# A change to a kernel

A Trainium2 kernel in raw Bass. Each change is traced through the code before it is run; then its result is given, and at the end why.

## The inputs

From the reference program:

~~~python
D_MODEL = 1024
BATCH = 1
SEQ = 1024
DEPTH = 1
N_MEM = 256
RET_HEADS = 4
RET_DV = D_MODEL // 2 // RET_HEADS
RET_DK = RET_DV // 2
RET_QK_W = RET_HEADS * RET_DK
RET_V_W = RET_HEADS * RET_DV
DIFF_HEADS = 4
DIFF_DH = D_MODEL // 2 // DIFF_HEADS // 2
DIFF_DV = 2 * DIFF_DH
DIFF_QK_W = DIFF_HEADS * 2 * DIFF_DH
DIFF_V_W = DIFF_HEADS * DIFF_DV
MIX_W = RET_V_W + DIFF_V_W
IN_COLS = 2 * RET_QK_W + 2 * RET_V_W + 2 * DIFF_QK_W + DIFF_V_W
XATTN_HEADS = 4
XATTN_DH = D_MODEL // XATTN_HEADS
D_FF = ((8 * D_MODEL // 3 + 127) // 128) * 128
RET_CHUNK = 128
Q_BLOCK = 128
ROPE_BASE = 10000.0
EPS = 1e-6
CHUNK = 64
N_MIXERS = 2
N_POOL_LAYERS = (DEPTH + N_MIXERS - 1) // N_MIXERS
N_GLA_LAYERS = DEPTH // N_MIXERS
POOL_WIDTH = D_MODEL
POOL_WINDOWS = (2, 4, 8, 16)
POOL_GROUPS = len(POOL_WINDOWS)
POOL_GROUP_DIM = POOL_WIDTH // POOL_GROUPS
GLA_HEADS = 4
GLA_KEY_WIDTH = D_MODEL // 2
GLA_VALUE_WIDTH = D_MODEL
GLA_HEAD_K = GLA_KEY_WIDTH // GLA_HEADS
def setup_inputs(seed=0):
    out = dict(first_inputs(seed))
    for name, value in second_inputs(seed + 1).items():
        if name != "x":
            out[name + "_2"] = value
    return out
def setup_inputs(seed=0):
    import zlib
    import numpy as np
    out = dict(_drawn_inputs(seed))
    spreads = {}
    factors = {'ffn1_norm': 4.518,
     'ret_out_norm': 7.858,
     'diff_lq1': 7.277,
     'diff_lk1': 8.0,
     'diff_out_norm': 5.625,
     'xattn_norm': 8.0,
     'mem_norm': 8.0,
     'ffn2_norm': 7.998,
     'norm_w_2': 4.281,
     'pool_group_b_2': 5.313,
     'final_norm_w_2': 7.99,
     'diff_lq2': 8.0,
     'diff_lk2': 8.0}
    for name, (base, spread) in spreads.items():
        noise = np.random.default_rng([zlib.crc32(name.encode()), seed]).standard_normal(out[name].shape)
        drawn = base * np.exp(spread * noise) if base else spread * noise
        out[name] = __import__('jax').numpy.asarray(drawn.astype(out[name].dtype))
    for name, factor in factors.items():
        out[name] = (out[name] * factor).astype(out[name].dtype)
    return out
~~~

## The kernel

This version passes the check below. Parts that the changes do not touch are left out, as marked.

~~~python
from contextlib import ExitStack
import numpy as np
import concourse.bass as bass
from concourse import mybir
ALU = mybir.AluOpType
ACT = mybir.ActivationFunctionType
AX = mybir.AxisListType
F32 = mybir.dt.float32
F32R = mybir.dt.float32r
P = 128
S = 1024
D = 1024
KT = D // P
TT = S // P
# ... lines 15 to 17 left out
M = 256
MT = M // P
H = 4
EPS = 1e-6
LAMBDA_INIT = 0.2
DIFF_SCALE = 0.125
XATTN_SCALE = 0.0625
# ... lines 25 to 27 left out
C_ID, C_MASK, C_ONES, C_DECAY, C_ZETA, C_XI, C_XI2, C_GCH, C_INV, C_COLS = (
# ... lines 29 to 52 left out
def plan():
    at, n, u = {}, 0, 0
# ... lines 55 to 68 left out
        at[name] = (n, u)
# ... lines 70 to 73 left out
def build(nc, a, consts, rot, spill, out):
    at = plan()
    N = {k: v[0] for k, v in at.items()}
    U = {k: v[1] for k, v in at.items()}
    UNITS = U["end"]
    R_XT, R_FFN1, R_WOUT, R_WO, R_FFN2 = 0, 8, 16, 24, 32
    with ExitStack() as ctx:
        sem = lambda name: ctx.enter_context(nc.semaphore(name))
# ... lines 82 to 86 left out
        def over(name, shape, dt, offset):
            return nc.alloc_sbuf_tensor_at(name, shape, dt, offset=offset)
        K1 = 1024
        a_xt = base[0]
        xt = here("xt", [P, KT, S])
        a_r0 = base[0]
# ... lines 93 to 97 left out
        PAD = 16
        t1, t2, t3 = (here(f"t{i}", [P, PAD + S]) for i in (1, 2, 3))
        T1, T2, T3 = (t[:, PAD:PAD + S] for t in (t1, t2, t3))
        a_acc = base[0]
        acc, rstd, acc2, rfin = here("acc", [P, S]), here("rstd", [P, S]), here("acc2", [P, S]), here("rfin", [P, S])
        cst = here("cst", [P, C_COLS])
# ... lines 104 to 109 left out
        ident, ones = cst[:, C_ID:C_ID + P], cst[:, C_ONES:C_ONES + P]
        xin = over("xin", [P, TT, D], F32, a_r1)
        grow = over("grow", [P, P], F32, a_r1 + 32 * K1)
        lrow = over("lrow", [P, 4, 64], F32, a_r1 + 33 * K1)
        pa = over("pa", [P, 16, S], F32, a_r1)
        pb = over("pb", [P, 8, S], F32, a_xt)
        pa_f, pb_f = pa[:].rearrange("p t n -> p (t n)"), pb[:].rearrange("p t n -> p (t n)")
# ... lines 117 to 137 stand in the diff
        turned, raw_out = acc2, rfin
        e = ((T1, T2), (acc[:], rstd[:]))
        memh, meml, kxh, kxl = (over(nm, [P, KT, M], F32R, a_r0 + 8 * K1 * i) for i, nm in enumerate(("memh", "meml", "kxh", "kxl")))
        vxh, vxl = (over(nm, [P, MT, D], F32R, w0 + 8 * K1 * i) for i, nm in enumerate(("vxh", "vxl")))
        vf = over("vf", [P, KT, M], F32, a_acc + 8 * K1)
        memr = over("memr", [P, MT, D], F32, a_acc + 8 * K1)
        qsh, qsl = (over(nm, [P, 2, KT, P], F32R, w0 + 16 * K1 + 8 * K1 * i) for i, nm in enumerate(("qsh", "qsl")))
        pxh, pxl = (over(nm, [P, 2, KT, P], F32R, a_r0 + 8 * K1 * i) for i, nm in enumerate(("pxh", "pxl")))
        ex = (T1, T2)
        outrow = (T1, T2)
        fgain, frow = acc, acc2
        ps = ctx.enter_context(nc.psum_tensor("ps", [P, 4, S], F32))
        bank = lambda b: ps[:, b // 2, (b % 2) * 512:(b % 2) * 512 + 512]
        s_cst, s_vec, s_lrow, s_x, s_rot, s_mem, s_frow = map(sem, ("s_cst", "s_vec", "s_lrow", "s_x", "s_rot", "s_mem", "s_frow"))
        s_raw = [sem("s_raw0"), sem("s_raw1")]
        s_whi, s_wlo = sem("s_whi"), sem("s_wlo")
        s_mm, s_evac = sem("s_mm"), sem("s_evac")
        s_stat, s_ms = sem("s_stat"), sem("s_ms")
        s_setup_act, s_setup_dve, s_lam = sem("s_setup_act"), sem("s_setup_dve"), sem("s_lam")
        s_sqrt, s_rstd, s_sq2, s_acc2 = map(sem, ("s_sqrt", "s_rstd", "s_sq2", "s_acc2"))
        s_ahi, s_alo, s_sq, s_acc = sem("s_ahi"), sem("s_alo"), sem("s_sq"), sem("s_acc")
        s_silu, s_h, s_hhi, s_hlo = sem("s_silu"), sem("s_h"), sem("s_hhi"), sem("s_hlo")
        s_spill, s_reload = sem("s_spill"), sem("s_reload")
        s_dve, s_pool = sem("s_dve"), sem("s_pool")
        s_out = [sem("s_out0"), sem("s_out1")]
        (s_sg, s_rotd, s_qkh, s_qkl, s_vtr, s_ktr, s_vh, s_vl, s_kz, s_kzh, s_kzl, s_inner, s_inf, s_inh,
         s_inl, s_kv, s_r, s_rh, s_rl, s_o, s_rsq, s_rms, s_rroot, s_on, s_ytr, s_y) = map(sem, (
             "s_sg", "s_rotd", "s_qkh", "s_qkl", "s_vtr", "s_ktr", "s_vh", "s_vl", "s_kz", "s_kzh", "s_kzl",
             "s_inner", "s_inf", "s_inh", "s_inl", "s_kv", "s_r", "s_rh", "s_rl", "s_o", "s_rsq", "s_rms",
             "s_rroot", "s_on", "s_ytr", "s_y"))
        (s_dqh, s_dql, s_vt, s_dvtr, s_dvh, s_dvl, s_s, s_nm, s_exp, s_a, s_t, s_pth, s_ptl, s_pv, s_dsq,
# ... lines 169 to 174 stand in the diff
        (s_msq, s_mms, s_mroot, s_mn, s_mhi, s_mlo, s_khi, s_klo, s_vf, s_vxh, s_vxl, s_qh, s_ql, s_xs, s_xnm,
         s_xe, s_xn, s_xt, s_xph, s_xpl, s_xpv, s_xy, s_xyl, s_qc) = map(sem, (
             "s_msq", "s_mms", "s_mroot", "s_mn", "s_mhi", "s_mlo", "s_khi", "s_klo", "s_vf", "s_vxh", "s_vxl",
             "s_qh", "s_ql", "s_xs", "s_xnm", "s_xe", "s_xn", "s_xt", "s_xph", "s_xpl", "s_xpv", "s_xy", "s_xyl", "s_qc"))
        s_pd, s_phi, s_plo, s_psilu, s_pq, s_yy, s_fsq, s_fms, s_froot, s_fo = map(sem, (
            "s_pd", "s_phi", "s_plo", "s_psilu", "s_pq", "s_yy", "s_fsq", "s_fms", "s_froot", "s_fo"))
        def weights(name):
            return a[name].rearrange("l (k p) n -> p (l k) n", p=P)
        def landed(u):
            rotary = max(0, min(2, (u - U["win"]) // 2 + 1))
            return 16 * (u // 2 + 1 + (H - 1) * rotary)
        block = ctx.enter_context(nc.Block())
        @block.sync
        def _(sp):
            sp.dma_start(cst[:], consts).then_inc(s_cst, 16)
            xv = a["x"].rearrange("b (t p) d -> p (b t) d", p=P)
            for t in range(0, TT, 2):
                sp.dma_start(xin[:, t:t + 2], xv[:, t:t + 2]).then_inc(s_x, 16)
            def load(u, j, src, kn=KT, first=False):
                if not first:
                    sp.wait_ge(s_wlo, u - 1)
                sp.dma_start(raw[:, j, 0:kn], src).then_inc(s_raw[j], 16)
            def ffn(f, first):
                wg, wu = weights(f + "_w_gate"), weights(f + "_w_up")
                wd = weights(f + "_w_down")
                for c, (t0, k) in enumerate(CHUNKS):
# ... lines 201 to 210 left out
                    with sp.Fori(0, 2) as i:
                        for j in range(4):
                            load(u + 4 * i + j, j % 2, wd[:, t0:t0 + k, bass.ds(i * (4 * P) + j * P, P)], k)
            def project(u, w, count, col0=0):
                with sp.Fori(0, count // 4) as i:
                    for j in range(4):
                        load(u + 4 * i + j, j % 2, w[:, :, bass.ds(i * (4 * P) + (col0 + j * P), P)])
            ffn("ffn1", True)
            win = weights("w_in")
            for j in range(4):
                sp.wait_ge(s_wlo, U["win"] + j - 1)
                for h in range(H):
                    col = (j // 2) * 256 + 64 * h + 32 * (j % 2)
# ... lines 224 to 236 stand in the diff
            sp.dma_start(memr[:], a["mem"].rearrange("b (t p) d -> p (b t) d", p=P)).then_inc(s_mem, 16)
            project_units("wout", weights("w_out"), range(2, KT))
            project(U["wq"], weights("xattn_wq"), KT)
            project(U["wkv"], weights("xattn_wkv"), 2 * KT)
            project(U["wo"], weights("xattn_wo"), KT)
            ffn("ffn2", False)
            win2 = weights("pool_in_w_2")
            project(U["pool_u"], win2, KT)
            wg2 = a["pool_group_w_2"].rearrange("l g (k p) n -> p (l g) k n", p=P)
            for g in range(4):
                u = U["pool_g"] + 4 * g
# ... lines 248 to 251 left out
                if g == 0:
                    sp.wait_ge(s_stat, 6)
                    sp.dma_start(frow[0:1, :], a["final_norm_w_2"].rearrange("(o d) -> o d", o=1)).then_inc(s_frow, 16)
            project(U["pool_out"], weights("pool_out_w_2"), KT)
            for t in range(TT):
                sp.wait_ge(s_evac, N["final"] + t + 1)
                sp.dma_start(out[0, t * P:(t + 1) * P, :], outrow[t % 2]).then_inc(s_out[t % 2], 16)
            for j in range(2):
                sp.wait_ge(s_out[j], 16 * TT // 2)
        @block.tensor
        def _(pe):
# ... lines 263 to 266 left out
            def product(out_ap, pairs, first=True, last=True):
                for i, (lhs, rhs) in enumerate(pairs):
                    mm = pe.matmul(out_ap, lhs, rhs, start=first and i == 0, stop=last and i == len(pairs) - 1,
                                   skip_group_check=True)
                return mm
            def unit(n, u, j, slot, rh, rl, kts=range(KT), cols=S, ready=None):
# ... lines 273 to 284 left out
                mm.then_inc(s_mm, 1)
# ... lines 286 to 310 left out
            def ffn(f, rh, rl, hh, hl, r, pairs0):
                pairs = pairs0
# ... lines 313 to 321 left out
            pe.transpose(ps[:, 0, 0:G_ROWS], grow[0:G_ROWS, :], cst[0:G_ROWS, C_ID:C_ID + G_ROWS])
            pe.wait_ge(s_lam, 1)
            pe.matmul(ps[:, 0, 512:514], cst[0:1, C_ONES:C_ONES + P], small[0:1, 4:6], start=True, stop=True).then_inc(s_mm, 1)
            for m in range(KT):
                n = N["xt"] + m
                slot_free(n)
                for t in range(TT):
                    if m == 0 and t == 0:
                        pe.wait_ge(s_x, 16 * TT // 2)
                    mm = pe.transpose(ps[:, n % 4, t * P:(t + 1) * P], xin[:, t, m * P:(m + 1) * P], ident)
                mm.then_inc(s_mm, 1)
# ... lines 333 to 339 stand in the diff
                for h in range(H):
                    mm = pe.transpose(bank(4)[:, h * P:(h + 1) * P], vc[:, h], ident)
                mm.then_inc(s_vtr, 1)
# ... lines 343 to 384 stand in the diff
                if not first:
                    pe.wait_ge(s_y, i)
# ... lines 387 to 401 stand in the diff
            def scores(i, t, c):
                g = 8 * i + t
                w = (t + 1) * P
                rows = slice(64 * c, 64 * c + 64)
                pe.wait_ge(s_exp, 2 * g + c + 1)
                for c0 in range(0, w, 512):
                    c1 = min(c0 + 512, w)
                    product(ps[:, c, c0:c1], [(qq[rows, t * P:w], kk[rows, c0:c1])
                                              for qq, kk in ((dqh, dkh), (dqh, dkl), (dql, dkh))], last=False)
# ... lines 411 to 432 left out
            def turn_output(i, half, last=False):
                if half == 0:
                    pe.wait_ge(s_don, i + 1)
                pe.wait_ge(s_oadd, 8 * i + (12 if not last else 10) + half * (not last))
# ... lines 437 to 563 left out
        def _(act):
# ... lines 565 to 569 left out
            def loop_step(n0, u0, i, j):
                act.wait_ge(s_mm, 4 * i + (n0 + j + 1))
                act.wait_ge(s_raw[j % 2], 32 * i + landed(u0 + j + 2))
                act.activation(w_hi[:, j % 2], raw[:, j % 2], ACT.Copy).then_inc(s_whi, 1)
# ... lines 574 to 584 left out
            def root():
                roots[0] += 1
                act.wait_ge(s_ms, roots[0])
                act.activation(T2, T1, ACT.Sqrt).then_inc(s_sqrt, 1)
            def ffn(f, hh, pairs0, residual):
                pairs = pairs0
                hh_f = hh[:].rearrange("p t n -> p (t n)")
                for c, (t0, k) in enumerate(CHUNKS):
                    n0, u0 = N[f"{f}_up{c}"], U[f"{f}_up{c}"]
                    def up(i, opens=False):
                        for q in range(2):
# ... lines 596 to 599 left out
                            act.activation(T2, T1, ACT.Silu).then_inc(s_silu, 1)
                            loop_step(n0, u0, i, 2 * q + 1)
                            act.wait_ge(s_h, 2 * i + (pairs + q + 1))
                            act.wait_ge(s_rstd, 1)
                            act.activation(hh_f[:, bass.ds(i * (2 * S) + q * S, S)], T1, ACT.Copy).then_inc(s_hhi, 1)
# ... lines 605 to 624 left out
            act.dma_start(grow[G_RET:G_RET + H, :], a["ret_out_norm"].rearrange("l h p -> (l h) p")).then_inc(s_vec, 16)
            act.dma_start(grow[G_DIFF:G_DIFF + H, :], a["diff_out_norm"].rearrange("l h p -> (l h) p")).then_inc(s_vec, 16)
# ... lines 627 to 630 left out
            act.activation(mask_r[:], cst[:, C_MASK:C_MASK + P], ACT.Copy).then_inc(s_setup_act, 1)
            act.wait_ge(s_dve, 2)
            act.activation(small[0:1, 2:4], small[0:1, 0:2], ACT.Exp).then_inc(s_setup_act, 1)
            for u in range(2):
                act.wait_ge(s_raw[u], 16)
                act.activation(w_hi[:, u], raw[:, u], ACT.Copy).then_inc(s_whi, 1)
            act.wait_ge(s_evac, 1)
            for m in range(KT):
                n = N["xt"] + m
                act.wait_ge(s_mm, n + 1)
                act.activation(r0h[:, m], ps[:, n % 4], ACT.Copy, scale=gain[:, G_FFN1 + m:G_FFN1 + m + 1]).then_inc(s_ahi, 1)
                if m >= 2:
                    act.wait_ge(s_acc, m - 1)
                act.activation((T2, T3)[m % 2], ps[:, n % 4], ACT.Square).then_inc(s_sq, 1)
                act.activation(xt[:, m], ps[:, n % 4], ACT.Copy).then_inc(s_evac, 1)
            ffn("ffn1", r1h, 0, lambda n, m: split_residual(n, R_FFN1, m, r0h, gain[:, G_MIX:G_MIX + KT]))
            for j in range(4):
# ... lines 648 to 692 stand in the diff
                w = (t + 1) * P
                act.wait_ge(s_nm, 2 * (8 * i + t) + c + 1)
                act.wait_ge(s_t, 8 * i + t + 1)
                col = 2 * (t % 2) + c
                act.activation(e[t % 2][c][:, 0:w], ps[:, c, 0:w], ACT.Exp, bias=small[:, 16 + col:17 + col],
                               scale=DIFF_SCALE, accum_out=small[:, 20 + col:21 + col]).then_inc(s_exp, 1)
            def square_output(i):
                act.wait_ge(s_oadd, 8 * i + TT + 2)
                act.activation(turned[:], raw_out[:], ACT.Square).then_inc(s_dsq, 1)
# ... lines 702 to 704 left out
            def split_weights(g, t, reused):
# ... lines 706 to 708 left out
                act.activation(pth[:, t % 4, 0:t + 1].rearrange("p t n -> p (t n)"), ps[:, 2, 0:(t + 1) * P], ACT.Copy).then_inc(s_pth, 1)
            def head(i, first):
# ... lines 711 to 716 left out
                act.activation(dqh[:], q, ACT.Copy).then_inc(s_dqh, 1)
                act.activation(dkh[:], k, ACT.Copy).then_inc(s_dqh, 1)
# ... lines 719 to 726 left out
                act.activation(dv[:, :, 0], ps[:, 2].rearrange("p (t n) -> p t n", t=TT), ACT.Copy).then_inc(s_dvh, 1)
# ... lines 728 to 742 left out
            def split_output(count, src, xh, g=None):
                for k in range(KT):
                    scale = g[:, k:k + 1] if g is not None else 1.0
                    act.activation(xh[:, k], src[:, k], ACT.Copy, scale=scale).then_inc(s_yhi, 1)
            act.wait_ge(s_dy, 2 * H)
            split_output(0, y, r1h, ygain)
            act.wait_ge(s_mem, 16)
            for t in range(MT):
                act.activation((T3, T2)[t], memr[:, t], ACT.Square, accum_out=small[:, t:t + 1]).then_inc(s_msq, 1)
# ... lines 752 to 780 left out
            def xexp(i, par, first):
# ... lines 782 to 784 left out
                for h in range(H):
                    ins = act.activation(ex[par][:, h * M:(h + 1) * M], ps[:, 3 * par, h * M:(h + 1) * M], ACT.Exp, scale=XATTN_SCALE,
# ... lines 787 to 846 left out
        def _(dve):
# ... lines 848 to 858 left out
            def loop_step(n0, u0, i, j):
                dve.wait_ge(s_whi, 4 * i + (u0 + j + 3))
                dve.tensor_tensor(w_lo[:, j % 2], raw[:, j % 2], w_hi[:, j % 2].bitcast(F32), ALU.subtract).then_inc(s_wlo, 1)
                dve.wait_ge(s_wlo, 4 * i + (u0 + j + 3))
                dve.wait_ge(s_mm, 4 * i + (n0 + j + 1))
# ... lines 864 to 888 left out
            def ffn(f, hh, hl, pairs0, split):
                pairs = pairs0
                hh_f, hl_f = (t[:].rearrange("p t n -> p (t n)") for t in (hh, hl))
                xt_f = xt[:].rearrange("p t n -> p (t n)")
                for c, (t0, k) in enumerate(CHUNKS):
# ... lines 894 to 914 left out
                    if c < len(CHUNKS) - 1:
                        with dve.Fori(0, 2) as i:
                            for j in range(4):
# ... lines 918 to 920 left out
                                dve.scalar_tensor_tensor(out=xt_f[:, at_m], in0=ps[:, (n0 + j) % 4], scalar=0.5, in1=xt_f[:, at_m],
                                                         op0=ALU.mult, op1=ALU.add).then_inc(s_evac, 1)
# ... lines 923 to 936 left out
            for c in (4, 5):
                ins = dve.tensor_scalar(small[0:1, c:c + 1], small[0:1, 6:7], -LAMBDA_INIT, None, ALU.add)
                if c == 4:
                    link(ins)
            ins.then_inc(s_lam, 1)
            dve.wait_ge(s_mm, 1)
# ... lines 943 to 947 left out
            for u in range(2):
                dve.wait_ge(s_whi, u + 1)
                dve.tensor_tensor(w_lo[:, u], raw[:, u], w_hi[:, u].bitcast(F32), ALU.subtract).then_inc(s_wlo, 1)
            for m in range(KT):
                dve.wait_ge(s_evac, N["xt"] + m + 1)
                dve.scalar_tensor_tensor(out=r0l[:, m], in0=xt[:, m], scalar=gain[:, G_FFN1 + m:G_FFN1 + m + 1],
                                         in1=r0h[:, m].bitcast(F32), op0=ALU.mult, op1=ALU.subtract).then_inc(s_alo, 1)
                if m == 0:
                    dve.tensor_copy(acc[:], T2).then_inc(s_acc, 1)
                else:
                    dve.wait_ge(s_acc, m)
                    dve.tensor_tensor(acc[:], acc[:], (T2, T3)[m % 2], ALU.add).then_inc(s_acc, 1)
            ffn("ffn1", r1h, r1l, 0, lambda m: split_residual(R_FFN1, m, r0h, r0l, gain[:, G_MIX:G_MIX + KT]))
            for j in range(4):
                step(N["win"] + j, U["win"] + j, j % 2)
                if j == 0:
                    factors(N["win"], rstd)
                dve.tensor_tensor(pa[:, j], ps[:, (N["win"] + j) % 4], rstd[:], ALU.mult).then_inc(s_evac, 1)
            for dst, begin, count, first in ((pa_f, 1, 16, 0), (pb_f, 0, 8, 16)):
                if first == 16:
                    dve.wait_ge(s_spill, 16)
                with dve.Fori(begin, count // 4) as i:
                    for j in range(4):
                        loop_step(N["win"] + first, U["win"] + first, i, j)
                        dve.tensor_tensor(dst[:, bass.ds(i * (4 * S) + j * S, S)], ps[:, (N["win"] + first + j) % 4], rstd[:],
# ... lines 973 to 1008 stand in the diff
                dve.wait_ge(s_ra, 4 * i + 1)
# ... lines 1010 to 1042 stand in the diff
                col = 2 * (t % 2) + c
                dve.wait_ge(s_s, k + 1)
                dve.tensor_reduce(small[:, 52 + c:53 + c], ps[:, c, 0:(t + 1) * P], AX.X, ALU.max).then_inc(s_mx, 1)
                dve.wait_ge(s_mx, k + 1)
                dve.tensor_scalar(small[:, 16 + col:17 + col], small[:, 52 + c:53 + c], -DIFF_SCALE, None, ALU.mult).then_inc(s_nm, 1)
            def combine(i, t):
# ... lines 1049 to 1058 left out
                dve.scalar_tensor_tensor(out=e1, in0=e1, scalar=small[:, 50:51], in1=e0, op0=ALU.mult, op1=ALU.add).then_inc(s_a, 1)
# ... lines 1060 to 1062 left out
            def split_weights(g, t):
                dve.wait_ge(s_pth, g + 1)
                dve.tensor_tensor(ptl[:, t % 4, 0:t + 1].rearrange("p t n -> p (t n)"), ps[:, 2, 0:(t + 1) * P],
                                  pth[:, t % 4, 0:t + 1].rearrange("p t n -> p (t n)").bitcast(F32), ALU.subtract).then_inc(s_ptl, 1)
            def add_output(g, t):
# ... lines 1068 to 1072 left out
                dve.tensor_tensor(raw_out[:, at_t], raw_out[:, at_t], o[:, 0:P], ALU.add).then_inc(s_oadd, 1)
            def mean_square(i):
                dve.wait_ge(s_dsq, i + 1)
                dve.tensor_reduce(small[:, 40:48], turned[:].rearrange("p (t n) -> p t n", t=TT), AX.X, ALU.add).then_inc(s_dn, 1)
# ... lines 1077 to 1080 left out
                dve.tensor_scalar(small[:, 24:32], small[:, 40:48], EPS, None, ALU.add).then_inc(s_dms, 1)
            def normalize_output(i):
# ... lines 1083 to 1087 left out
                dve.tensor_tensor(turned[:].rearrange("p (t n) -> p t n", t=TT), raw_out[:].rearrange("p (t n) -> p t n", t=TT),
                                  small[:, 40:48].unsqueeze(2).to_broadcast([P, TT, P]), ALU.mult).then_inc(s_don, 1)
                dve.wait_ge(s_don, i + 1)
            def keep_output(i, half, at):
                dve.wait_ge(s_dytr, 2 * i + half + 1)
                dve.tensor_copy(y_f[:, at], bank(7 - half)).then_inc(s_dy, 1)
            def head(i, first):
                q, k, v = (bass.ds(i * S + c * S, S) if not first else slice(c * S, (c + 1) * S) for c in (12, 0, 4))
                dve.tensor_copy(T3, pb_f[:, v]).then_inc(s_vt, 1)
# ... lines 1097 to 1099 left out
                dve.tensor_tensor(dkl[:], pb_f[:, k], dkh[:].bitcast(F32), ALU.subtract).then_inc(s_dql, 1)
# ... lines 1101 to 1153 left out
            for t in range(MT):
                ins = dve.tensor_scalar(memr[:, t], memr[:, t], small[:, 6 + t:7 + t], None, ALU.mult)
# ... lines 1156 to 1172 left out
            for q in range(2):
                n = N["memt"] + q
                for k in range(4):
                    f = 4 * q + k
                    dve.wait_ge(s_mhi, 4 * q + 4)
                    ins = dve.scalar_tensor_tensor(out=meml[:, f], in0=ps[:, n % 4, k * M:(k + 1) * M], scalar=gain[:, G_MEM + f:G_MEM + f + 1],
# ... lines 1179 to 1237 left out
            def pool_factors():
# ... lines 1239 to 1244 left out
                dve.tensor_scalar(T1, T3, 1.0 / D, EPS, ALU.mult, ALU.add).then_inc(s_ms2, 1)
                inverse(rstd)
                link(dve.tensor_tensor(rstd[:], rstd[:], rfin[:], ALU.mult))
            for t in range(KT):
# ... lines 1249 to 1254 left out
                dve.tensor_tensor(T1, ps[:, n % 4], rstd[:], ALU.mult).then_inc(s_evac, 1)
                dve.wait_ge(s_evac, n + 1)
                src, dst, other = t1, t2, t3
                for k in range(g + 1):
                    sh = 1 << k
                    link(dve.tensor_tensor(dst[:, PAD:], src[:, PAD:], src[:, PAD - sh:PAD - sh + S], ALU.add))
                    src, dst, other = dst, (t3 if dst is t2 else t2), None
# ... lines 1262 to 1266 left out
                dve.tensor_tensor(dst[:, head], small[:, 0:PAD], t1[:, head], ALU.subtract).then_inc(s_pd, 1)
                dve.wait_ge(s_phi, t + 1)
                dve.tensor_tensor(r1l[:, t], dst[:, PAD:], r1h[:, t].bitcast(F32), ALU.subtract).then_inc(s_plo, 1)
            for g in range(4):
                n, u = N["pool_g"] + 4 * g, U["pool_g"] + 4 * g
                for j in range(2):
                    step(n + j, u + j, j)
                    dve.tensor_tensor((T1, T2)[j], ps[:, (n + j) % 4], rstd[:], ALU.mult).then_inc(s_evac, 1)
                for j in range(2):
                    f = 2 * g + j
                    step(n + 2 + j, u + 2 + j, j)
                    dve.tensor_scalar(T3, ps[:, (n + 2 + j) % 4], gain[:, G_PB + f:G_PB + f + 1], gain[:, G_PS + f:G_PS + f + 1],
                                      ALU.add, ALU.mult).then_inc(s_evac, 1)
                    dve.wait_ge(s_evac, n + 3 + j)
                    dve.wait_ge(s_psilu, f + 1)
                    dve.tensor_tensor(T3, T3, (T1, T2)[j], ALU.mult).then_inc(s_yy, 1)
                    dve.wait_ge(s_phi, KT + f + 1)
                    dve.tensor_tensor(r1l[:, f], T3, r1h[:, f].bitcast(F32), ALU.subtract).then_inc(s_plo, 1)
            n = N["fgain"]
            dve.wait_ge(s_mm, n + 1)
            dve.tensor_copy(fgain[:], ps[:, n % 4]).then_inc(s_evac, 1)
            for m in range(KT):
# ... lines 1289 to 1292 left out
                step(n, U["pool_out"] + m, m % 2)
                dve.tensor_tensor(xt[:, m], x1, ps[:, n % 4], ALU.add).then_inc(s_evac, 1)
            for t in range(TT):
                n = N["final"] + t
                dve.wait_ge(s_fsq, t + 1)
                dve.tensor_scalar(small[:, 8 + t:9 + t], small[:, t:t + 1], 1.0 / D, EPS, ALU.mult, ALU.add).then_inc(s_fms, 1)
                dve.wait_ge(s_froot, t + 1)
                link(dve.reciprocal(small[:, 24 + t:25 + t], small[:, 16 + t:17 + t]))
                if t >= 2:
                    dve.wait_ge(s_out[t % 2], 16 * (t // 2))
                dve.scalar_tensor_tensor(out=outrow[t % 2], in0=ps[:, n % 4], scalar=small[:, 24 + t:25 + t], in1=fgain[:],
# ... lines 1304 to 1310 stand in the diff
                if not first:
                    pool.wait_ge(s_qkl, i)
                    pool.wait_ge(s_ktr, i)
                for k, (half, table) in enumerate(((left, cos), (right, sin), (left, sin), (right, cos))):
                    pool.tensor_tensor(rtmp[k], half, table(i), ALU.mult).then_inc(s_pool, 1)
# ... lines 1316 to 1323 stand in the diff
            def query_tile(i, par, at, first):
                if not first:
                    pool.wait_ge(s_xs, i - 1)
                pool.tensor_copy(qsh[:, par], r1h[:, :, at])
                pool.tensor_copy(qsl[:, par], r1l[:, :, at]).then_inc(s_qc, 1)
            pool.wait_ge(s_ql, KT)
            pool.wait_ge(s_mm, N["wq"] + KT)
            query_tile(0, 0, slice(0, P), True)
            query_tile(1, 1, slice(P, 2 * P), True)
            with pool.Fori(1, TT // 2) as i:
                for par in range(2):
# ... lines 1335 to 1353 left out
~~~

## The check

Each version is built for the chip and then run in the instruction-level simulator with its race detector on. The run must end, and the outputs must be finite and agree with the reference within bounds. A version can fail by a data race, a semaphore race, a deadlock, NaN or inf, wrong values, a read of memory that it has not written, or a refusal by the build. The simulator fills memory that was never written with NaN and refuses most reads of bytes that still belong to an earlier tile. The race detector takes semaphore waits and drains, with what follows from them, as order. Queue order serves between TensorE's matmuls and transposes, except in the row-tile case below; on another engine it does not order a compute instruction's write after an earlier compute instruction's read, whatever the distance. It also counts as data races, when nothing orders them, two engines on one PSUM bank and 32-partition quadrant, reads included; two matmuls from different row tiles of one tiling mode into one bank and quadrant; and two Pool instructions in which different Q7 cores both read or both write the same 16 partitions, the cores being counted from each operand's start partition. A wait on an engine's compute instruction covers its earlier compute instructions. Most reads of SBUF or PSUM bytes last written under another tensor's name are refused, padding included.

## Change 1, to the kernel above

~~~diff
--- before.py
+++ after.py
@@ -117,21 +117,19 @@
         y = over("y", [P, 8, S], F32, a_r0)
         y_f = y[:].rearrange("p t n -> p (t n)")
         w0 = a_r0 + 32 * K1
-        rott = over("rott", [P, 2, S], F32, a_acc)
-        qk = over("qk", [P, 4, P], F32, w0 + 8 * K1)
-        qkh, qkl = over("qkh", [P, 4, P], F32R, w0 + 10 * K1), over("qkl", [P, 4, P], F32R, w0 + 12 * K1)
-        vc = over("vc", [P, 4, P], F32, w0 + 14 * K1)
-        rvh, rvl = over("rvh", [P, 4, P], F32R, w0 + 16 * K1), over("rvl", [P, 4, P], F32R, w0 + 18 * K1)
-        kz = over("kz", [P, 2, P], F32, w0 + 20 * K1)
-        kzh, kzl = over("kzh", [P, 2, P], F32R, w0 + 21 * K1), over("kzl", [P, 2, P], F32R, w0 + 22 * K1)
-        inh, inl = over("inh", [P, 4, P], F32R, w0 + 23 * K1), over("inl", [P, 4, P], F32R, w0 + 25 * K1)
-        rs = over("rs", [P, 2, P], F32, w0 + 27 * K1)
-        rsh, rsl = over("rsh", [P, 2, P], F32R, w0 + 28 * K1), over("rsl", [P, 2, P], F32R, w0 + 29 * K1)
-        rtmp_a = over("rtmp_a", [P, 2, 2, P], F32, w0 + 30 * K1)
-        rtmp = [rtmp_a[:, 0], rtmp_a[:, 1]] + [T3[:, c:c + 2 * P].rearrange("p (c n) -> p c n", c=2) for c in (4 * P, 6 * P)]
-        inf = T1[:, 0:512].rearrange("p (h n) -> p h n", h=4)
-        rsq = T2[:, 0:512].rearrange("p (h n) -> p h n", h=4)
-        on = T3[:, 0:512].rearrange("p (h n) -> p h n", h=4)
+        rcos, rsin = T2, T3
+        rtmp = [T1[:, c:c + 2 * P].rearrange("p (c n) -> p c n", c=2) for c in (0, 2 * P, 4 * P, 6 * P)]
+        inf, rsq, on = (t.rearrange("p (h n) -> p h n", h=4) for t in (acc[:, 0:512], acc[:, 512:1024], rstd[:, 0:512]))
+        qk, vc = (acc2[:, c:c + 512].rearrange("p (c n) -> p c n", c=4) for c in (0, 512))
+        w1 = a_r0 + 16 * K1
+        qbh, qbl = over("qbh", [P, 2, 2, H, P], F32R, w1), over("qbl", [P, 2, 2, H, P], F32R, w1 + 8 * K1)
+        rbh, rbl = over("rbh", [P, 2, H, P], F32R, w0), over("rbl", [P, 2, H, P], F32R, w0 + 4 * K1)
+        qkh, qkl = over("qkh", [P, 2, 4, P], F32R, w0 + 8 * K1), over("qkl", [P, 2, 4, P], F32R, w0 + 12 * K1)
+        rvh, rvl = over("rvh", [P, 2, 4, P], F32R, w0 + 16 * K1), over("rvl", [P, 2, 4, P], F32R, w0 + 20 * K1)
+        kz = over("kz", [P, 2, P], F32, w0 + 24 * K1)
+        kzh, kzl = over("kzh", [P, 2, P], F32R, w0 + 25 * K1), over("kzl", [P, 2, P], F32R, w0 + 26 * K1)
+        inh, inl = over("inh", [P, 4, P], F32R, w0 + 27 * K1), over("inl", [P, 4, P], F32R, w0 + 29 * K1)
+        rs = over("rs", [P, 2, P], F32, w0 + 31 * K1)
         dqh, dql, dkh, dkl = (over(nm, [P, S], F32R, w0 + 4 * K1 * i) for i, nm in enumerate(("dqh", "dql", "dkh", "dkl")))
         dv = over("dv", [P, TT, 2, P], F32R, w0 + 16 * K1)
         pth, ptl = (over(nm, [P, 4, TT, P], F32R, a_r1 + 16 * K1 * i) for i, nm in enumerate(("pth", "ptl")))
@@ -169,6 +167,7 @@
          s_dms, s_droot, s_don, s_dytr, s_dy) = map(sem, (
              "s_dqh", "s_dql", "s_vt", "s_dvtr", "s_dvh", "s_dvl", "s_s", "s_nm", "s_exp", "s_a", "s_t",
              "s_pth", "s_ptl", "s_pv", "s_dsq", "s_dms", "s_droot", "s_don", "s_dytr", "s_dy"))
+        s_qb, s_zero, s_zero2 = sem("s_qb"), sem("s_zero"), sem("s_zero2")
         s_oc, s_oadd = sem("s_oc"), sem("s_oadd")
         s_rtile, s_itile, s_ms2, s_ra, s_mx, s_da, s_dn, s_xa = map(sem, ("s_rtile", "s_itile", "s_ms2", "s_ra", "s_mx", "s_da", "s_dn", "s_xa"))
         s_yhi, s_ylo = sem("s_yhi"), sem("s_ylo")
@@ -224,13 +223,14 @@
                     sp.dma_start(raw[:, j % 2, :, 32 * h:32 * h + 32], win[:, :, col:col + 32]).then_inc(s_raw[j % 2], 16)
             sp.wait_ge(s_acc, R_FFN1 + KT)
             sp.dma_start(spill, xt[:]).then_inc(s_spill, 16)
+            sp.wait_ge(s_rstd, 2)
+            sp.dma_start(rcos, rot[:, 0]).then_inc(s_rot, 16)
+            sp.dma_start(rsin, rot[:, 1]).then_inc(s_rot, 16)
             project(U["win"] + 4, win, 20, 4 * P)
             def project_units(name, w, js):
                 for j in js:
                     load(U[name] + j, j % 2, w[:, :, j * P:(j + 1) * P])
             project_units("wout", weights("w_out"), (0, 1))
-            sp.wait_ge(s_evac, N["win"] + 24)
-            sp.dma_start(rott[:], rot).then_inc(s_rot, 16)
             sp.wait_ge(s_dql, H)
             sp.dma_start(xt[:], spill).then_inc(s_reload, 16)
             sp.wait_ge(s_dy, 2 * H)
@@ -333,7 +333,7 @@
             ffn("ffn1", r0h, r0l, r1h, r1l, R_XT, 0)
             opening("win", 24, r0h, r0l, [(acc, s_acc, R_FFN1 + KT)], (s_alo, R_FFN1))
             pe.wait_ge(s_evac, N["win"] + 24)
-            def retention_scores(i, first):
+            def retention_transposes(i, first):
                 pe.wait_ge(s_rotd, i + 1)
                 if not first:
                     pe.wait_ge(s_vl, i)
@@ -343,42 +343,36 @@
                 for c in range(2):
                     mm = pe.transpose(bank(5)[:, c * P:(c + 1) * P], qk[:, 2 + c], ident)
                 mm.then_inc(s_ktr, 1)
-                pe.wait_ge(s_qkl, i + 1)
+            def retention_scores(i, par, first):
+                pe.wait_ge(s_qb, i + 1)
                 if not first:
                     pe.wait_ge(s_inf, i)
-                for h in range(H):
-                    rows = slice(32 * h, 32 * h + 32)
-                    if h >= 2:
-                        pe.wait_ge(s_itile, 2 * i + h - 1)
-                    pairs = [(kk[rows, 2 + c], qq[rows, c]) for c in range(2) for kk, qq in ((qkh, qkh), (qkh, qkl), (qkl, qkh))]
-                    mm = product(bank(h % 2)[:, h // 2 * P:(h // 2 + 1) * P], pairs)
-                    if h < 2:
-                        mm.then_inc(s_itile, 1)
+                block_q = lambda t, c: t[:, par, c].rearrange("p h n -> p (h n)")
+                mm = product(bank(0), [(kk[:, par, 2 + c], block_q(qq, c)) for c in range(2)
+                                       for kk, qq in ((qkh, qbh), (qkh, qbl), (qkl, qbh))])
                 mm.then_inc(s_inner, 1)
-            def retention_output(i, first):
+            def retention_share(i, par, first):
                 pe.wait_ge(s_kzl, i + 1)
-                pe.wait_ge(s_vl, i + 1)
                 if not first:
                     pe.wait_ge(s_r, i)
-                vh, vl = rvh[:].rearrange("p h n -> p (h n)"), rvl[:].rearrange("p h n -> p (h n)")
+                vh, vl = (t[:, par].rearrange("p h n -> p (h n)") for t in (rvh, rvl))
                 for c in range(2):
                     mm = product(bank(2 + c), [(kzh[:, c], vh), (kzh[:, c], vl), (kzl[:, c], vh)])
                 mm.then_inc(s_kv, 1)
+            def retention_output(i, par, first, second=False):
                 pe.wait_ge(s_inl, i + 1)
                 if not first:
                     pe.wait_ge(s_rl, i)
-                    pe.wait_ge(s_on, i)
+                    if not second:
+                        pe.wait_ge(s_on, i - 1)
+                out_bank = bank(1 if par else 6)
                 for h in range(H):
-                    rows = slice(32 * h, 32 * h + 32)
-                    o = bank(6)[:, h * P:(h + 1) * P]
-                    mm = product(o, [(inh[:, h], rvh[:, h]), (inh[:, h], rvl[:, h]), (inl[:, h], rvh[:, h])], last=first)
-                    if not first:
-                        if h > 0:
-                            pe.wait_ge(s_rtile, 3 * (i - 1) + h)
-                        mm = product(o, [(qq[rows, c], rr[rows, c]) for c in range(2)
-                                         for qq, rr in ((qkh, rsh), (qkh, rsl), (qkl, rsh))], first=False)
-                        if h < H - 1:
-                            mm.then_inc(s_rtile, 1)
+                    mm = product(out_bank[:, h * P:(h + 1) * P], [(inh[:, h], rvh[:, par, h]), (inh[:, h], rvl[:, par, h]),
+                                                                  (inl[:, h], rvh[:, par, h])], last=first)
+                if not first:
+                    block_r = lambda t, c: t[:, c].rearrange("p h n -> p (h n)")
+                    mm = product(out_bank, [(qq[:, par, c], block_r(rr, c)) for c in range(2)
+                                            for qq, rr in ((qkh, rbh), (qkh, rbl), (qkl, rbh))], first=False)
                 mm.then_inc(s_o, 1)
             def retention_turn(i, first):
                 pe.wait_ge(s_on, i + 1)
@@ -387,15 +381,26 @@
                 for h in range(H):
                     mm = pe.transpose(bank(7)[:, h * P:(h + 1) * P], on[:, h], ident)
                 mm.then_inc(s_ytr, 1)
-            retention_scores(0, True)
-            retention_output(0, True)
-            retention_scores(1, False)
-            retention_turn(0, True)
-            with pe.Fori(1, TT - 1) as i:
-                retention_output(i, False)
-                retention_scores(i + 1, False)
-                retention_turn(i, False)
-            retention_output(TT - 1, False)
+            def retention_step(i, par, second=False):
+                retention_transposes(i + 1, False)
+                retention_share(i, par, False)
+                retention_output(i, par, False, second)
+                retention_turn(i - 1, second)
+                retention_scores(i + 1, 1 - par, False)
+            retention_transposes(0, True)
+            pe.wait_ge(s_zero, 1)
+            retention_scores(0, 0, True)
+            retention_transposes(1, False)
+            retention_share(0, 0, True)
+            retention_output(0, 0, True)
+            retention_scores(1, 1, False)
+            retention_step(1, 1, True)
+            retention_step(2, 0)
+            with pe.Fori(1, 3) as i:
+                retention_step(2 * i + 1, 1)
+                retention_step(2 * i + 2, 0)
+            retention_output(TT - 1, 1, False)
+            retention_turn(TT - 2, False)
             retention_turn(TT - 1, False)
             pe.wait_ge(s_y, TT)
             pe.sem_inc(s_t, 2)
@@ -648,45 +653,86 @@
                 step(N["win"] + j, U["win"] + j, j % 2)
                 if j == 0:
                     root()
-            with act.Fori(0, 5) as i:
+            with act.Fori(0, 2) as i:
+                for j in range(4):
+                    loop_step(N["win"] + 4, U["win"] + 4, i, j)
+            act.wait_ge(s_evac, N["win"] + 12)
+            act.activation(pa[:, 8:12], pa[:, 8:12], ACT.Silu).then_inc(s_sg, 1)
+            with act.Fori(2, 5) as i:
                 for j in range(4):
                     loop_step(N["win"] + 4, U["win"] + 4, i, j)
             act.wait_ge(s_evac, N["win"] + 24)
-            act.activation(pa[:, 8:12], pa[:, 8:12], ACT.Silu).then_inc(s_sg, 1)
-            def retention_split(i, first):
+            def block_diagonal(dst, src):
+                for h in range(H):
+                    rows = slice(32 * h, 32 * h + 32)
+                    ins = act.activation(dst[rows, :, h], src[rows], ACT.Copy)
+                return ins
+            def queries(i, par, first):
                 act.wait_ge(s_rotd, i + 1)
                 if not first:
+                    act.wait_ge(s_o, i - 1)
+                act.activation(qkh[:, par], qk, ACT.Copy).then_inc(s_qkh, 1)
+                act.wait_ge(s_qkh, i + 1)
+                block_diagonal(qbh[:, par], qkh[:, par, 0:2])
+            def low_queries(i, par):
+                act.wait_ge(s_qkl, i + 1)
+                block_diagonal(qbl[:, par], qkl[:, par, 0:2]).then_inc(s_qb, 1)
+            def values(i, par):
+                act.wait_ge(s_vtr, i + 1)
+                act.activation(rvh[:, par], bank(4).rearrange("p (h n) -> p h n", h=4), ACT.Copy).then_inc(s_vh, 1)
+            def keys(i, first):
+                act.wait_ge(s_kz, i + 1)
+                if not first:
+                    act.wait_ge(s_kv, i)
+                act.activation(kzh[:], kz[:], ACT.Copy).then_inc(s_kzh, 1)
+            def split_scores(i, first):
+                act.wait_ge(s_inf, i + 1)
+                if not first:
                     act.wait_ge(s_o, i)
-                act.activation(qkh[:], qk[:], ACT.Copy).then_inc(s_qkh, 1)
-                act.wait_ge(s_vtr, i + 1)
-                act.activation(rvh[:], bank(4).rearrange("p (h n) -> p h n", h=4), ACT.Copy).then_inc(s_vh, 1)
-                act.wait_ge(s_kz, i + 1)
-                act.activation(kzh[:], kz[:], ACT.Copy).then_inc(s_kzh, 1)
-            def retention_scores(i):
-                act.wait_ge(s_inf, i + 1)
                 act.activation(inh[:], inf, ACT.Copy).then_inc(s_inh, 1)
-            def retention_norm(i):
+            def square(i, par):
                 act.wait_ge(s_o, i + 1)
-                act.activation(rsq, bank(6).rearrange("p (h n) -> p h n", h=4), ACT.Square).then_inc(s_rsq, 1)
-            def retention_root(i):
+                act.activation(rsq, bank(1 if par else 6).rearrange("p (h n) -> p h n", h=4), ACT.Square).then_inc(s_rsq, 1)
+            def root_square(i):
                 act.wait_ge(s_rms, i + 1)
                 act.activation(small[:, 8:12], small[:, 4:8], ACT.Sqrt).then_inc(s_rroot, 1)
-            def retention_state(i):
+            def split_state(i):
                 act.wait_ge(s_r, i + 1)
-                act.activation(rsh[:], rs[:], ACT.Copy).then_inc(s_rh, 1)
-            def retention_step(i):
-                retention_norm(i)
-                retention_state(i)
-                retention_split(i + 1, False)
-                retention_root(i)
-                retention_scores(i + 1)
-            retention_split(0, True)
-            retention_scores(0)
-            retention_step(0)
-            with act.Fori(1, TT - 1) as i:
-                retention_step(i)
-            retention_norm(TT - 1)
-            retention_root(TT - 1)
+                act.wait_ge(s_o, i + 1)
+                block_diagonal(rbh[:], rs[:]).then_inc(s_rh, 1)
+            def retention_step(i, par):
+                split_state(i - 1)
+                split_scores(i, False)
+                square(i - 1, 1 - par)
+                queries(i + 1, 1 - par, False)
+                values(i + 1, 1 - par)
+                root_square(i - 1)
+                low_queries(i + 1, 1 - par)
+                keys(i + 1, False)
+            act.wait_ge(s_zero2, 1)
+            queries(0, 0, True)
+            values(0, 0)
+            low_queries(0, 0)
+            keys(0, True)
+            split_scores(0, True)
+            act.wait_ge(s_rotd, 2)
+            act.activation(qkh[:, 1], qk, ACT.Copy).then_inc(s_qkh, 1)
+            act.wait_ge(s_qkh, 2)
+            block_diagonal(qbh[:, 1], qkh[:, 1, 0:2])
+            values(1, 1)
+            low_queries(1, 1)
+            keys(1, False)
+            retention_step(1, 1)
+            retention_step(2, 0)
+            with act.Fori(1, 3) as i:
+                retention_step(2 * i + 1, 1)
+                retention_step(2 * i + 2, 0)
+            split_state(TT - 2)
+            split_scores(TT - 1, False)
+            square(TT - 2, 0)
+            root_square(TT - 2)
+            square(TT - 1, 1)
+            root_square(TT - 1)
             act.wait_ge(s_y, TT)
             act.sem_inc(s_exp, 2)
             def exps(i, t, c):
@@ -973,36 +1019,42 @@
                                           ALU.mult).then_inc(s_evac, 1)
             zeta = cst[:, C_ZETA:C_ZETA + P].unsqueeze(1).to_broadcast([P, 2, P])
             decay = cst[:, C_DECAY:C_DECAY + 4 * P].rearrange("p (h n) -> p h n", h=4)
-            def retention_split(i):
+            def low_queries(i, par):
                 dve.wait_ge(s_qkh, i + 1)
-                dve.tensor_tensor(qkl[:], qk[:], qkh[:].bitcast(F32), ALU.subtract).then_inc(s_qkl, 1)
+                dve.tensor_tensor(qkl[:, par], qk, qkh[:, par].bitcast(F32), ALU.subtract).then_inc(s_qkl, 1)
+            def low_values(i, par):
+                dve.wait_ge(s_vh, i + 1)
+                dve.tensor_tensor(rvl[:, par], bank(4).rearrange("p (h n) -> p h n", h=4), rvh[:, par].bitcast(F32),
+                                  ALU.subtract).then_inc(s_vl, 1)
+            def decayed_keys(i):
                 dve.wait_ge(s_ktr, i + 1)
                 dve.tensor_tensor(kz[:], bank(5)[:, 0:2 * P].rearrange("p (c n) -> p c n", c=2), zeta, ALU.mult).then_inc(s_kz, 1)
-                dve.wait_ge(s_vh, i + 1)
-                dve.tensor_tensor(rvl[:], bank(4).rearrange("p (h n) -> p h n", h=4), rvh[:].bitcast(F32), ALU.subtract).then_inc(s_vl, 1)
+            def low_keys(i):
                 dve.wait_ge(s_kzh, i + 1)
                 dve.tensor_tensor(kzl[:], kz[:], kzh[:].bitcast(F32), ALU.subtract).then_inc(s_kzl, 1)
-            def retention_scores(i):
+            def decayed_scores(i):
                 dve.wait_ge(s_inner, i + 1)
-                scores = ps[:, 0].rearrange("p (b h n) -> p h b n", b=2, h=4)[:, 0:2]
-                dve.tensor_tensor(inf.rearrange("p (h b) n -> p h b n", b=2), scores, decay.rearrange("p (h b) n -> p h b n", b=2),
-                                  ALU.mult).then_inc(s_inf, 1)
+                dve.tensor_tensor(inf, bank(0).rearrange("p (h n) -> p h n", h=4), decay, ALU.mult).then_inc(s_inf, 1)
+            def low_scores(i):
                 dve.wait_ge(s_inh, i + 1)
                 dve.tensor_tensor(inl[:], inf, inh[:].bitcast(F32), ALU.subtract).then_inc(s_inl, 1)
-            def retention_state(i, first):
+            def state(i, first):
                 dve.wait_ge(s_kv, i + 1)
-                for c in range(2):
-                    for h in range(H):
-                        rows, kv = slice(32 * h, 32 * h + 32), bank(2 + c)[32 * h:32 * h + 32, h * P:(h + 1) * P]
-                        if first:
-                            ins = dve.tensor_copy(rs[rows, c], kv)
-                        else:
-                            ins = dve.scalar_tensor_tensor(out=rs[rows, c], in0=rs[rows, c], scalar=cst[rows, C_GCH:C_GCH + 1],
-                                                           in1=kv, op0=ALU.mult, op1=ALU.add)
+                for h in range(H):
+                    rows = slice(32 * h, 32 * h + 32)
+                    kv = ps[rows, 1].rearrange("p (c h n) -> p c h n", c=2, h=4)[:, :, h]
+                    if first:
+                        ins = dve.tensor_copy(rs[rows], kv)
+                    else:
+                        ins = dve.scalar_tensor_tensor(out=rs[rows], in0=rs[rows], scalar=cst[rows, C_GCH:C_GCH + 1],
+                                                       in1=kv, op0=ALU.mult, op1=ALU.add)
                 ins.then_inc(s_r, 1)
-            def split_state(i):
+            def low_state(i):
                 dve.wait_ge(s_rh, i + 1)
-                dve.tensor_tensor(rsl[:], rs[:], rsh[:].bitcast(F32), ALU.subtract).then_inc(s_rl, 1)
+                for h in range(H):
+                    rows = slice(32 * h, 32 * h + 32)
+                    ins = dve.tensor_tensor(rbl[rows, :, h], rs[rows], rbh[rows, :, h].bitcast(F32), ALU.subtract)
+                ins.then_inc(s_rl, 1)
             def mean_squares(i):
                 dve.wait_ge(s_rsq, i + 1)
                 dve.tensor_reduce(small[:, 12:16], rsq, AX.X, ALU.add).then_inc(s_ra, 1)
@@ -1010,33 +1062,62 @@
                 dve.tensor_tensor(small[:, 56:60], small[:, 12:16], cst[:, C_XI2:C_XI2 + 4], ALU.mult).then_inc(s_ra, 1)
                 dve.wait_ge(s_ra, 4 * i + 2)
                 dve.tensor_scalar(small[:, 4:8], small[:, 56:60], EPS, None, ALU.add).then_inc(s_rms, 1)
-            def normalize(i):
+            def normalize(i, par, first=False):
                 dve.wait_ge(s_rroot, i + 1)
                 dve.reciprocal(small[:, 12:16], small[:, 8:12]).then_inc(s_ra, 1)
                 dve.wait_ge(s_ra, 4 * i + 3)
                 dve.tensor_tensor(small[:, 60:64], small[:, 12:16], cst[:, C_XI:C_XI + 4], ALU.mult).then_inc(s_ra, 1)
                 dve.wait_ge(s_ra, 4 * i + 4)
-                dve.tensor_tensor(on, bank(6).rearrange("p (h n) -> p h n", h=4),
+                if not first:
+                    dve.wait_ge(s_ytr, i)
+                dve.tensor_tensor(on, bank(1 if par else 6).rearrange("p (h n) -> p h n", h=4),
                                   small[:, 60:64].unsqueeze(2).to_broadcast([P, 4, P]), ALU.mult).then_inc(s_on, 1)
             def retention_gate(i, at):
                 dve.wait_ge(s_ytr, i + 1)
                 dve.tensor_tensor(y[:, 0:4, at], bank(7).rearrange("p (h n) -> p h n", h=4), pa[:, 8:12, at], ALU.mult).then_inc(s_y, 1)
-            def retention_step(i, at, first):
-                retention_state(i, first)
-                split_state(i)
-                mean_squares(i)
-                retention_split(i + 1)
-                normalize(i)
-                retention_scores(i + 1)
-                retention_gate(i, at)
+            def retention_step(i, par, at, second=False):
+                decayed_scores(i)
+                low_state(i - 1)
+                low_scores(i)
+                mean_squares(i - 1)
+                low_queries(i + 1, 1 - par)
+                low_values(i + 1, 1 - par)
+                decayed_keys(i + 1)
+                normalize(i - 1, 1 - par, second)
+                state(i, False)
+                low_keys(i + 1)
+                retention_gate(i - 1, at)
+            dve.wait_ge(s_mm, N["win"] + 24)
+            dve.memset(qbh[:].bitcast(F32), 0.0)
+            dve.memset(qbl[:].bitcast(F32), 0.0).then_inc(s_zero2, 1)
             dve.wait_ge(s_sg, 1)
-            retention_split(0)
-            retention_scores(0)
-            retention_step(0, slice(0, P), True)
-            with dve.Fori(1, TT - 1) as i:
-                retention_step(i, bass.ds(i * P, P), False)
+            low_queries(0, 0)
+            low_values(0, 0)
+            decayed_keys(0)
+            dve.memset(rbh[:].bitcast(F32), 0.0)
+            dve.memset(rbl[:].bitcast(F32), 0.0).then_inc(s_zero, 1)
+            low_keys(0)
+            decayed_scores(0)
+            low_scores(0)
+            low_queries(1, 1)
+            low_values(1, 1)
+            decayed_keys(1)
+            state(0, True)
+            low_keys(1)
+            dve.wait_ge(s_zero, 1)
+            retention_step(1, 1, slice(0, P), True)
+            retention_step(2, 0, slice(P, 2 * P))
+            with dve.Fori(1, 3) as i:
+                retention_step(2 * i + 1, 1, bass.ds(i * (2 * P), P))
+                retention_step(2 * i + 2, 0, bass.ds(i * (2 * P) + P, P))
+            decayed_scores(TT - 1)
+            low_state(TT - 2)
+            low_scores(TT - 1)
+            mean_squares(TT - 2)
+            normalize(TT - 2, 0)
+            retention_gate(TT - 2, slice((TT - 2) * P, (TT - 1) * P))
             mean_squares(TT - 1)
-            normalize(TT - 1)
+            normalize(TT - 1, 1)
             retention_gate(TT - 1, slice((TT - 1) * P, TT * P))
             def maximum(i, t, c):
                 k = 2 * (8 * i + t) + c
@@ -1304,7 +1385,7 @@
                                          op0=ALU.mult, op1=ALU.mult).then_inc(s_evac, 1)
         @block.gpsimd
         def _(pool):
-            cos, sin = (lambda i, k=k: rott[:, k:k + 1, bass.ds(i * P, P)].to_broadcast([P, 2, P]) for k in range(2))
+            cos, sin = (lambda i, t=t: t[:, bass.ds(i * P, P)].unsqueeze(1).to_broadcast([P, 2, P]) for t in (rcos, rsin))
             def retention_chunk(i, first):
                 at_i = bass.ds(i * P, P)
                 left, right = pa[:, 0:4:2, at_i], pa[:, 1:4:2, at_i]
@@ -1316,8 +1397,9 @@
                 pool.wait_ge(s_pool, 4 * i + 4)
                 pool.tensor_tensor(qk[:, 0:4:2], rtmp[0], rtmp[1], ALU.subtract)
                 pool.tensor_tensor(qk[:, 1:4:2], rtmp[2], rtmp[3], ALU.add)
-                pool.tensor_copy(vc[:], pa[:, 4:8, at_i]).then_inc(s_rotd, 1)
-            pool.wait_ge(s_rot, 16)
+                pool.tensor_copy(vc, pa[:, 4:8, at_i]).then_inc(s_rotd, 1)
+            pool.wait_ge(s_rot, 32)
+            pool.wait_ge(s_evac, N["win"] + 8)
             retention_chunk(0, True)
             with pool.Fori(1, TT) as i:
                 retention_chunk(i, False)
~~~

### Trace

1. Hunks in order.
   - Layout: `rcos, rsin = T2, T3`; `rtmp` in T1; `inf`, `rsq` in acc, `on` in rstd, `qk`, `vc` in acc2. New `qbh/qbl` at a_r0+16K, `rbh/rbl` at w0; `qkh/qkl/rvh/rvl` gain a parity dimension.
   - Semaphores `s_qb`, `s_zero`, `s_zero2`.
   - SP: the rotary table loads early into T2/T3, on s_rot.
   - PE: scores become one block-diagonal product in bank 0; shares stay in banks 2 and 3; outputs go to bank 6 (even) or 1 (odd); the order is pipelined.
   - ACT: Silu moves inside the projection; block-diagonal copies; new order.
   - DVE: `low_values` now precedes `decayed_keys`; memsets; new order.
   - Pool: `s_rot` 32 and `s_evac` N["win"]+8.

2. Space. From w0 in KiB: rbh 0-4, rbl 4-8, qkh 8-12, qkl 12-16, rvh 16-20, rvl 20-24, kz 24-25, kzh 25-26, kzl 26-27, inh 27-29, inl 29-31, rs 31-32. `qbh` and `qbl` take 8 KiB each, a_r0+16K to 32K, beside `y[:, 0:4]` and not on it. Nothing overlaps.

3. Rotary load. Could SP overwrite T2 or T3 in use? It waits `s_acc` R_FFN1+KT and then `s_rstd` 2. The body of `inverse` is left out; with one increment per norm factor, 2 is the `win` factor, after the Sqrt result in T2 was read. The wait needs only `win` unit 0, whose successors 1 to 3 are loaded before it, so SP does not block itself. Pool waits the full 32, and `s_evac` N["win"]+8 covers pa[:, 0:8].

4. Silu split. ACT's loops (0,2) and (2,5) cover units 4-11 and 12-23. Before waiting for evac 12 ACT has converted unit 13, giving s_whi U+14, which is what DVE's step for unit 11 asks (8+U+3+3). No cycle there.

5. Zeroed operands. `qbh/qbl` are cleared after `s_mm` N["win"]+24, and ACT waits `s_zero2`. `rbh/rbl` are cleared before `s_zero`, and ACT's later write follows `s_r`. The off-diagonal blocks therefore hold zeros under the right names. Each block copy starts at partition 0, 32, 64 or 96 for input and output alike. The scores product gives [key, (h, query)], which matches `decay`.

6. Single-buffer reuse. `kz`: `decayed_keys(i+1)` overwrites what `low_keys(i)` read. DVE waits `s_inh` i+1 in between, which follows `s_inf` i+1, a later DVE instruction than `low_keys(i)`; closed. `rs`: `state(i)` after `low_state(i-1)` is closed by `dve.wait_ge(s_ra, ...)` inside `mean_squares`, a wait on a later DVE instruction. `qkh` slots: `queries(i+1)` waits s_o i, so output(i-1) and the earlier scores(i-1) are done.

7. Banks 6 and 1: output(i) waits `s_on` i-1, which is normalize(i-2), the same bank's last reader. Bank 0 waits `s_inf`, banks 2 and 3 wait `s_r`, bank 4 waits `s_vl`.

8. Bank 5: what holds `retention_transposes(i)` behind `decayed_keys(i-1)`, which reads `bank(5)[:, 0:2 * P]`? The function waits only `pe.wait_ge(s_rotd, i + 1)` and `pe.wait_ge(s_vl, i)`. Formerly DVE issued the kz product before the `s_vl` subtraction, so s_vl covered it. Now `low_values` comes first, so `s_vl` no longer covers the kz read.
   - transposes(1): PE has waited `s_zero` 1, and the rbh/rbl memsets follow `decayed_keys(0)` on DVE. Ordered.
   - Middle trip, transposes(4) in step 3: PE's step 2 ran turn(1), waiting s_on 2. That is normalize(1) in DVE step 2, after `decayed_keys(3)`. Ordered. The same holds for transposes(3) through turn(0), and up to transposes(7).
   - transposes(2) in step 1: no `retention_turn` has run. PE's waits since transposes(1) are s_kzl 1, s_inl 1, s_qb 2, s_inf 1, then s_rotd 3 and s_vl 2.

9. Each of those waits followed back for i=2. DVE's prologue runs `low_keys(0)` (kzl 1), `decayed_scores(0)` (inf 1), `low_scores(0)` (inl 1), `low_queries(1, 1)` (qkl 2), `low_values(1, 1)` (vl 2), `decayed_keys(1)` (kz 2). The s_qb 2 increment comes from ACT after s_qkl 2 and `values(1, 1)`; ACT waits kz 2 only afterwards, in `keys(1, False)`. Pool's chunk 2, the source of s_rotd 3, waits `s_qkl` 2 and `s_ktr` 2. The latest DVE instruction any path reaches is the vl 2 one, just before `decayed_keys(1)`. Hence PE's write of bank 5 for chunk 2 and DVE's read of bank 5 for chunk 1 are unordered. Bank and all four quadrants are the same, as are the bytes. The four bank 4 transposes issued in front give time, but no semaphore order. The Trainium skill's PSUM page says a bank and quadrant shared by two engines needs a semaphore guard. The fault stands whatever the timing.

10. Accumulation in `retention_output`. Each head's first matmul has start=True into its 128 columns of one bank; after all four heads, the state product runs over 512 columns with first=False. The Trainium skill's PSUM page states that a starting matmul clears the written bits of the whole 2 KiB bank in the quadrants it writes. Head 3's start thus clears the bits of heads 0 to 2. The first state matmul then overwrites their inner sums and adds only for head 3. The old code finished each head's state terms before the next head's start. So from chunk 1 on, heads 0 to 2 lose their inner part: finite but wrong numbers, met only at the output comparison.

11. Deadlock, briefly. PE step 1 needs rotd 3, r 1, inl 2, rl 1, on 1, qb 3 in turn; DVE and ACT step 1 supply them in a compatible order, and `normalize(i-1)` asks only ytr i-1, from the previous PE step. The tail pairs output(7), turn(6), turn(7) with DVE's tail. No cycle appears.

12. Two faults remain. The bank 5 conflict between `decayed_keys(1)` and `retention_transposes(2)` lacks an ordering path on every schedule and is met while the kernel runs. The lost partial sums would show only when outputs are compared. The forecast is a data race, with wrong values behind it.

Verdict before the run: it fails with a data race (chance of passing: 4 in 100).

### Result

The version failed with a data race.

~~~text
PsumBankConflict: PSUM bank conflict (core 0): PE WRITE(ps) and the earlier DVE READ(ps) both use PSUM bank 5, partitions 0-31, and nothing orders them: the earlier instruction is DVE instruction #293 and engine PE is only synchronized with DVE instructions through #292.
Prior Instruction I-10929 : DVE TensorTensor wait:S[s_ktr]>=2 out=[dt.float32@kz_86_set:[[256, 128], [1, 256]]] in=[dt.float32@ps_set+2560:[[4096, 128], [1, 256]], dt.float32@cst_64_set+896:[[1097, 128], [0, 2], [1, 128]]] op=AluOpType.mult  update:S[s_kz]++1
Current Instruction I-3038 :  PE Matmult out=[dt.float32@ps_set+2560:[[4096, 128], [1, 128]]] in=[dt.float32@cst_64_set:[[1097, 128], [1, 128]], dt.float32@acc2_62_set+256:[[1024, 128], [1, 128]]] start_tensor_calc=True stop_tensor_calc=True is_transpose=True tile_size=(128, 128) tile_position=(0, 0) 
~~~

## Trying a fix

Steps 8 and 9 found this: DVE #293, waiting `s_ktr` 2, is `decayed_keys(1)`; the PE transpose of `acc2` into bank 5 is chunk 2's, synchronized only through #292, `low_values(1, 1)`. `s_kz` supplies the missing edge. Step 10's lost head sums are mended too, by issuing the state product first.

~~~diff
--- before.py
+++ after.py
@@ -338,4 +338,5 @@
                 if not first:
                     pe.wait_ge(s_vl, i)
+                    pe.wait_ge(s_kz, i)
                 for h in range(H):
                     mm = pe.transpose(bank(4)[:, h * P:(h + 1) * P], vc[:, h], ident)
@@ -367,11 +368,11 @@
                         pe.wait_ge(s_on, i - 1)
                 out_bank = bank(1 if par else 6)
+                if not first:
+                    block_r = lambda t, c: t[:, c].rearrange("p h n -> p (h n)")
+                    product(out_bank, [(qq[:, par, c], block_r(rr, c)) for c in range(2)
+                                       for qq, rr in ((qkh, rbh), (qkh, rbl), (qkl, rbh))], last=False)
                 for h in range(H):
                     mm = product(out_bank[:, h * P:(h + 1) * P], [(inh[:, h], rvh[:, par, h]), (inh[:, h], rvl[:, par, h]),
-                                                                  (inl[:, h], rvh[:, par, h])], last=first)
-                if not first:
-                    block_r = lambda t, c: t[:, c].rearrange("p h n -> p (h n)")
-                    mm = product(out_bank, [(qq[:, par, c], block_r(rr, c)) for c in range(2)
-                                            for qq, rr in ((qkh, rbh), (qkh, rbl), (qkl, rbh))], first=False)
+                                                                  (inl[:, h], rvh[:, par, h])], first=first)
                 mm.then_inc(s_o, 1)
             def retention_turn(i, first):
~~~

Waiting `s_kz` i puts `decayed_keys(i-1)` before the next bank 5 transposes; its inputs come from earlier PE work, so no cycle appears. The state product now starts all 512 columns once, and the four heads add without another start. Chunk 0 keeps its separate starts, since nothing is added after them. The operands' waits already stand in front of both products. An unseen conflict in the left-out lines or the new rotary load is the remaining risk. Chance of passing: 83 in 100.

The patched version passed the check.

The run confirms both mended places together; neither hunk was tested alone, and the patched version was not run on a chip. The patch cures the faults. The added `s_kz` wait stands ahead of the bank 4 transposes too, so for chunk 2 they can no longer overlap `decayed_keys(1)`, whose bank they do not touch; placed in front of the bank 5 loop it would leave them free. The change's pipelined order stays, and no further place to mend shows.

## Why change 1 failed

The rule deciding the reported fault is from the check: two engines on one bank and quadrant need order. In the kernel before the change, the `kz` product stood ahead of the `rvl` subtraction, so one `s_vl` wait covered both reads.

The Trainium skill's PSUM page agrees that a TensorE write colliding with a VectorE read there raises an error and spoils the read, so a run on a chip can go wrong too; not run.

The trace in hindsight. The forecast was right, by the right cause. Steps 8 and 9 decided it.

Step 11 is false in "asks only ytr i-1": `normalize` also waits on `s_rroot`, from ACT, and on its own `s_ra` counts. It is also false that DVE and ACT step 1 supply all of the listed counts: `r 1` comes from `state(0, True)` in the DVE prologue, and `rotd 3` from Pool's chunk 2. Its conclusion of no cycle is not upset.

Step 7 gives the `s_on` wait to every output(i), but output(1) skips it through `second`; nothing is lost, since bank 1 has no earlier retention reader.

Step 3 rested on the left-out body of `inverse`.

Step 10's second fault, head starts clearing the bank's written bits, follows from the PSUM page, but the failing version stopped before any comparison, so no run showed its wrong values.

To carry over. When two reads on one engine swap places and another engine waits on only one of them before rewriting what both read, check that the awaited read is still the later one, or that another wait orders the other read. Check the prologue too, where later waits have not yet run.
